# A change to a kernel

A Trainium2 kernel in raw Bass. Each change is traced through the code before it is run; then its result is given, and at the end why.

## The inputs

From the reference program:

~~~python
D_MODEL = 1024
BATCH = 1
SEQ = 512
DEPTH = 2
N_EVEN = (DEPTH + 1) // 2
N_ODD = DEPTH // 2
NORM_EPS = 1e-6
D_FF = 4 * D_MODEL
LRU_WIDTH = D_MODEL // 2
LRU_BLOCKS = 8
LRU_BLOCK = LRU_WIDTH // LRU_BLOCKS
CONV_WIDTH = 4
LRU_C = 8.0
RWKV_WIDTH = D_MODEL // 2
RWKV_HEAD = 64
RWKV_HEADS = RWKV_WIDTH // RWKV_HEAD
DECAY_LORA = 64
AAA_LORA = 64
GATE_LORA = 128
RWKV_LN_EPS = 64e-5
RWKV_COLS = 3 * RWKV_WIDTH + DECAY_LORA + AAA_LORA + GATE_LORA
AB_IN = 2 * LRU_WIDTH + RWKV_COLS
RET_HEADS = 4
RET_QK = D_MODEL
RET_V = 2 * D_MODEL
RET_DK = RET_QK // RET_HEADS
RET_DV = RET_V // RET_HEADS
RET_CHUNK = 128
RET_EPS = 1e-6
ROPE_BASE = 10000.0
RET_IN = 2 * RET_QK + 2 * RET_V
kernel_name = "hybrid_rglru_rwkv7_retention_trunk"
~~~

The reference program's inputs, by name, type and shape:

~~~text
x: float32 [1, 512, 1024]
norm_mix_pre: float32 [2, 1024]
norm_mix_post: float32 [2, 1024]
norm_ffn_pre: float32 [2, 1024]
norm_ffn_post: float32 [2, 1024]
ffn_w_in: float32 [2, 1024, 4096]
ffn_w_out: float32 [2, 4096, 1024]
ab_w_in: float32 [1, 1024, 2816]
ab_w_out: float32 [1, 1024, 1024]
lru_conv_w: float32 [1, 4, 512]
lru_conv_b: float32 [1, 512]
lru_wa: float32 [1, 8, 64, 64]
lru_ba: float32 [1, 512]
lru_wx: float32 [1, 8, 64, 64]
lru_bx: float32 [1, 512]
lru_lambda: float32 [1, 512]
rwkv_mu: float32 [1, 1792]
rwkv_w0: float32 [1, 512]
rwkv_w2: float32 [1, 64, 512]
rwkv_a0: float32 [1, 512]
rwkv_a2: float32 [1, 64, 512]
rwkv_g2: float32 [1, 128, 512]
rwkv_k_k: float32 [1, 512]
rwkv_k_a: float32 [1, 512]
rwkv_r_k: float32 [1, 512]
rwkv_ln_w: float32 [1, 512]
rwkv_ln_b: float32 [1, 512]
ret_w_in: float32 [1, 1024, 6144]
ret_w_out: float32 [1, 2048, 1024]
~~~

## The kernel

This version passes the check below. Parts that the changes do not touch are left out, as marked.

~~~python
from contextlib import ExitStack
import numpy as np
import concourse.bass as bass
from concourse import mybir
F32 = mybir.dt.float32
F32R = mybir.dt.float32r
ALU = mybir.AluOpType
ACT = mybir.ActivationFunctionType
P = 128
D = 1024
T = 512
KT = D // P
TT = T // P
FF = 4 * D
EPS = 1e-6
C = 64
# ... lines 17 to 20 left out
EXP_HALF = float(np.exp(-0.5))
RET_HEADS = 4
RET_DV = 512
CHUNK = 2048
RING = 3
QUARTERS = 4
def in_chunk(pair):
    return 4 * pair if pair else 1
def out_chunk(pair):
# ... lines 30 to 42 stand in the diff
V_LAM = V_MU_LORA + 2
V_MIX = V_LAM + PAIRS
V_ONE = V_MIX + 3 * PAIRS
NVEC = V_ONE + 1
# ... lines 47 to 55 left out
R_COS, R_SIN, R_DECAY = 0, T, 2 * T
NRET = 2 * T + RET_HEADS * T
# ... lines 58 to 77 left out
SERIES_OF = {name: (group, k, len(names.split())) for group, names in SERIES.items()
             for k, name in enumerate(names.split())}
def constants():
# ... lines 81 to 87 left out
    for at, r, k in ((K_D16T, col, row), (K_D16, row, col)):
        c[:, at:at + C] = (r > k) & (r // 16 == k // 16)
# ... lines 90 to 100 left out
    for h in range(RET_HEADS):
# ... lines 102 to 104 left out
class Count:
    def __init__(self):
        self.n = [0] * 8
    def next(self, b):
        self.n[b] += 1
        return self.n[b]
    def now(self, b):
        return self.n[b]
def trunk_kernel(nc, x, weights, pairs, vectors, const, ret_const, last_gain, out):
    with ExitStack() as ctx:
# ... lines 115 to 117 left out
        def S(name):
            name = SERIES_OF.get(name, (name,))[0]
            if name not in sems:
                sems[name] = ctx.enter_context(nc.semaphore(name))
            return sems[name]
        def nth(name, n):
            if name not in SERIES_OF:
                return S(name), n
            _, place, size = SERIES_OF[name]
# ... lines 127 to 130 left out
        fT = nc.alloc_sbuf_tensor_at("fT", [P, TT, D], F32, offset=f_at)
# ... lines 132 to 136 left out
        for i in range(RING):
            at = ring + i * 8 * CHUNK
# ... lines 139 to 183 left out
        S_low, gain_row = ffn("S_low", [4, 4, HALF], F32R), ffn("gain_row", D)
        hT = [h[:, :, t * P:(t + 1) * P] for t in range(TT)]
        S_high = nc.alloc_sbuf_tensor_at("S_high", [P, 4, 4, HALF], F32R, offset=start)
        first_squared = nc.alloc_sbuf_tensor_at("first_squared", [P, 4, T], F32, offset=start + 4 * KT * T)
        S_both = nc.alloc_sbuf_tensor_at("S_both", [P, 4, HALF], F32, offset=ffn.at - 4 * D)
# ... lines 189 to 193 left out
        for i in range(2):
            at = re.at
            over = Place(at)
            qH, kH = over(f"qH{i}", [2, T], F32R), over(f"kH{i}", [2, T], F32R)
            qL, kL = over(f"qL{i}", [2, T], F32R), over(f"kL{i}", [2, T], F32R)
            over = Place(at + 16 * T)
# ... lines 200 to 204 left out
            yv.append(nc.alloc_sbuf_tensor_at(f"yv{i}", [P, 4, T], F32, offset=re.at))
# ... lines 206 to 208 left out
        SC_AT, NSC = [0, 512, 896, 1152], 1280
        SH = re("SH", NSC, F32R)
        Sc = nc.alloc_sbuf_tensor_at("Sc", [P, NSC], F32, offset=re.at)
# ... lines 212 to 215 left out
        bank = [twin[i // 2][:, i % 2 * T:(i % 2 + 1) * T] for i in range(8)]
# ... lines 217 to 229 left out
        def gain(layer, kind, kt):
            i = V_NORM + (layer * 4 + kind) * KT + kt
            return vec[:, i:i + 1]
        def pv(q, pair):
# ... lines 234 to 252 stand in the diff
        def second_half_hi(act, c):
            act.wait_ge(S(f"raw_loaded{c}"), 16)
            nc.scalar.activation(WH[c][:, CHUNK // 2:], raw[c][:, CHUNK // 2:], ACT.Copy).then_inc(S("w_hi"), 1)
        def first_half_lo(dve, c):
            dve.wait_ge(S("half_hi"), c + 1)
            nc.vector.tensor_tensor(WL[c][:, :CHUNK // 2], raw[c][:, :CHUNK // 2], WH[c][:, :CHUNK // 2],
                                    ALU.subtract).then_inc(S("half_lo"), 1)
        def second_half_lo(dve, c):
            dve.wait_ge(S("w_hi"), c + 1)
            nc.vector.tensor_tensor(WL[c][:, CHUNK // 2:], raw[c][:, CHUNK // 2:], WH[c][:, CHUNK // 2:],
                                    ALU.subtract).then_inc(S("w_lo"), 1)
        def split_hi(act, c):
            if c < ALL_CHUNKS:
                i, n = c % RING, size(c)
                act.wait_ge(S(f"raw_loaded{i}"), c // RING * 16 + 16)
                nc.scalar.activation(WH[i][:, :n], raw[i][:, :n], ACT.Copy).then_inc(S("w_hi"), 1)
        def split_lo(dve, c):
            if c < ALL_CHUNKS:
                i, n = c % RING, size(c)
                dve.wait_ge(S("w_hi"), c + 1)
                nc.vector.tensor_tensor(WL[i][:, :n], raw[i][:, :n], WH[i][:, :n], ALU.subtract).then_inc(S("w_lo"), 1)
        def split_halves_hi(act, c, n):
            i, m = c % RING, CHUNK // 2
            act.wait_ge(S(f"raw_loaded{i}"), c // RING * 16 + 16)
            nc.scalar.activation(WH[i][:, :m], raw[i][:, :m], ACT.Copy).then_inc(S("first_hi"), 1)
            nc.scalar.activation(WH[i][:, m:], raw[i][:, m:], ACT.Copy).then_inc(S("w_hi"), 1)
        def split_halves_lo(dve, c, n):
            i, m = c % RING, CHUNK // 2
            dve.wait_ge(S("first_hi"), n + 1)
            nc.vector.tensor_tensor(WL[i][:, :m], raw[i][:, :m], WH[i][:, :m], ALU.subtract)
            dve.wait_ge(S("w_hi"), c + 1)
            nc.vector.tensor_tensor(WL[i][:, m:], raw[i][:, m:], WH[i][:, m:], ALU.subtract).then_inc(S("w_lo"), 1)
        def chunk_ready(pe, c):
            pe.wait_ge(S("w_lo"), c + 1)
        def wtile(c, row, col, width):
            o = row * width + col
            return WH[c % RING][:, o:o + P], WL[c % RING][:, o:o + P]
        def columns(c, j, rows=KT, width=2 * P):
            return [wtile(c, k, j * P, width) for k in range(rows)]
        def units(pe, use, banks, ws, xs, left=0, tile_ready=None, part=None):
            for b in banks if part is None or part[0] == 0 else ():
                n = use.next(b)
                if n > 1:
                    pe.wait_ge(S(f"acc_free{b}"), n - 1)
            for k, (xh, xl) in enumerate(xs):
                if part is not None and not part[0] <= k < part[1]:
# ... lines 299 to 301 left out
                for b, w in zip(banks, ws):
                    wh, wl = w[k]
                    first = k == (part[0] if part else 0) and b == banks[0]
                    mm = pe.matmul(bank[b][:], wh, xh, start=(k == 0), stop=False)
                    if first and left > 0:
                        mm.then_inc(S("chunk_left"), 1)
                    mm = pe.matmul(bank[b][:], wh, xl, start=False, stop=False)
                    if first and left > 1:
                        mm.then_inc(S("chunk_left"), 1)
                    mm = pe.matmul(bank[b][:], wl, xh, start=False, stop=(k == len(xs) - 1))
                    if k == len(xs) - 1:
                        mm.then_inc(S(f"acc_full{b}"), 1)
        def token_sums(pe, b, src, first, last):
# ... lines 315 to 348 left out
        def square_f(act, m, kt, use, b):
            act.wait_ge(S(f"acc_free{b}"), use.next(b))
# ... lines 351 to 378 left out
        def x_low(dve, m, layer, kind, kt):
            dve.wait_ge(S("x_hi"), m * KT + kt + 1)
            nc.vector.scalar_tensor_tensor(XL[:, kt, :], h[:, kt, :], gain(layer, kind, kt), XH[:, kt, :],
                                           ALU.mult, ALU.subtract).then_inc(S("x_lo"), 1)
# ... lines 383 to 434 left out
        def add_to_f(dve, use, b, m, first):
            n = use.next(b)
            dve.wait_ge(S(f"acc_full{b}"), n)
            if first:
                nc.vector.tensor_copy(f[:, m, :], bank[b][:]).then_inc(S(f"acc_free{b}"), 1)
            else:
                nc.vector.tensor_tensor(f[:, m, :], f[:, m, :], bank[b][:], ALU.add).then_inc(S(f"acc_free{b}"), 1)
# ... lines 442 to 447 left out
        def turn_h_act(act, t):
            act.wait_ge(S("h_turned"), t + 1)
            for n in range(2):
                to = hT[t][:, 4 * n:4 * n + 4, :]
                nc.scalar.activation(to, bank[4 + 2 * (t % 2) + n].rearrange("p (k c) -> p k c", c=P), ACT.Copy).then_inc(S("h_by_token"), 1)
        def out_by_token_pe(pe, use, c, done):
            for n, banks in enumerate(TOKEN_BANKS):
                for b in banks:
                    u = use.next(b)
                    if u > 1:
                        pe.wait_ge(S(f"acc_free{b}"), u - 1)
                for half in range(2):
                    cj = c + 4 + 2 * n + half
                    chunk_ready(pe, cj)
                    for t, b in enumerate(banks):
                        tok = slice(t * P, (t + 1) * P)
                        for k in range(4):
                            kt = 4 * half + k
                            if n == 0 and t == 0:
                                pe.wait_ge(S("a_lo"), done + kt + 1)
                            wh, wl = (w[cj % RING][:, k * T:(k + 1) * T] for w in (WH, WL))
                            mm = pe.matmul(bank[b][:], AH[:, kt, tok], wh, start=(kt == 0), stop=False)
                            if t == 0 and k == 0:
                                mm.then_inc(S("chunk_left"), 1)
                            pe.matmul(bank[b][:], AH[:, kt, tok], wl, start=False, stop=False)
                            mm = pe.matmul(bank[b][:], AL[:, kt, tok], wh, start=False, stop=(kt == KT - 1))
                        if half == 1:
                            mm.then_inc(S(f"acc_full{b}"), 1)
        def out_by_token_act(act, use, c, q):
            for n, banks in enumerate(TOKEN_BANKS):
                split_hi(act, c + 6 + 2 * n)
                for t, b in enumerate(banks):
                    u = use.next(b)
                    if q == QUARTERS - 1:
                        act.wait_ge(S(f"acc_free{b}"), u)
                        if n * TT + t >= 2:
                            act.wait_ge(S("token_squares"), n * TT + t - 1)
                        nc.scalar.activation(hn[:, t % 2, :], fT[:, t, n * T:(n + 1) * T], ACT.Square,
# ... lines 486 to 492 left out
        def out_by_token_dve(dve, use, c, q):
            def part(x, t, n):
                return x[:, t, n * T:(n + 1) * T]
            def stored(t):
                dve.wait_ge(S("token_rstd"), t + 1)
                for n in range(2):
                    dve.wait_ge(S("token_term"), n * TT + t + 1)
                    u, at = part(uT, t, n).rearrange("p (k c) -> p k c", c=P), hT[t][:, 4 * n:4 * n + 4, :]
                    nc.vector.scalar_tensor_tensor(at, u, post_rstd[:, t:t + 1], at, ALU.mult, ALU.add).then_inc(S("out_ready"), 1)
            for n, banks in enumerate(TOKEN_BANKS):
                split_lo(dve, c + 6 + 2 * n)
                for t, b in enumerate(banks):
                    u = use.next(b)
                    dve.wait_ge(S(f"acc_full{b}"), u)
                    if q == 0:
                        nc.vector.tensor_copy(part(fT, t, n), bank[b][:]).then_inc(S(f"acc_free{b}"), 1)
                    else:
                        nc.vector.tensor_tensor(part(fT, t, n), part(fT, t, n), bank[b][:],
                                                ALU.add).then_inc(S(f"acc_free{b}"), 1)
                    if q == QUARTERS - 1:
                        dve.wait_ge(S("gain_loaded"), 16)
                        dve.wait_ge(S(f"acc_free{b}"), u)
                        nc.vector.tensor_tensor(part(uT, t, n), part(fT, t, n), gain_row[:, n * T:(n + 1) * T],
# ... lines 516 to 523 left out
                                stored(t - 1)
                            dve.wait_ge(S("token_root"), t + 1)
                            nc.vector.reciprocal(post_rstd[:, t:t + 1],
                                                 post_root[:, t:t + 1]).then_inc(S("token_rstd"), 1)
                    if t == 1:
# ... lines 529 to 536 stand in the diff
                    [(AH[:, 4 + k, early], AL[:, 4 + k, early]) for k in range(4)],
                    [(AH[:, 4 + k, late], AL[:, 4 + k, late]) for k in range(4)],
                    summed(0), summed(1), summed(3), summed(2))
        SEVEN_BANKS = ((4, 5), (6, 7), (0, 1), (2, 3), (4, 5), (2, 3), (4, 5))
        ADDED = (False, False, False, False, True, True, True)
        def seven_pe(pe, use, c, q, done):
            for i, banks in enumerate(SEVEN_BANKS):
                ci = c + 4 + i
                chunk_ready(pe, ci)
                for t, b in enumerate(banks):
# ... lines 547 to 557 stand in the diff
                            mm.then_inc(S("chunk_left"), 1)
# ... lines 559 to 601 stand in the diff
            a12, a22 = squared[:, k % 2, 0:HALF], squared[:, k % 2, HALF:T]
            nc.vector.tensor_tensor(S_both[:, 0, :], a22, a21, ALU.subtract).then_inc(S("s_step"), 1)
            nc.vector.tensor_tensor(S_both[:, 2, :], a11, a21, ALU.subtract).then_inc(S("s_step"), 1)
            dve.wait_ge(S("s_step"), 4 * n + 1)
# ... lines 606 to 647 stand in the diff
                        ws = [columns(cj + k // 2, k % 2) for k in range(4)]
                        ready = x_tiles(pe, m)
                        units(pe, use, range(4), ws, X, 1, ready, (0, 6))
                        pre_sums_pe(pe, m)
# ... lines 652 to 657 left out
                    chunk_ready(pe, cj)
                    for k in range(2):
# ... lines 660 to 662 left out
                        if layer and q == 1 and j < 4 and k:
                            for t in (j, j + 1):
                                if t >= 2:
                                    pe.wait_ge(S("h_by_token"), 2 * t - 2)
                                else:
                                    for b in (4 + 2 * t, 5 + 2 * t):
                                        pe.wait_ge(S(f"acc_free{b}"), use.now(b))
                                turn_h_pe(pe, t)
                if layer:
                    if q == 1:
                        pe.wait_ge(S("h_by_token"), 2 * TT)
                    if q < SEVEN:
# ... lines 675 to 692 stand in the diff
                    else:
                        use.next(b)
                    if j % 2 == 0 and (q or j):
                        split_hi(act, c + j // 2 + 2)
# ... lines 697 to 704 stand in the diff
                post_root_act(act, m)
        def ffn_dve(dve, use, c0, m, layer):
            dve.wait_ge(S("rb_ready"), m + 1)
# ... lines 708 to 714 stand in the diff
                        dve.wait_ge(S(f"acc_full{b}"), u)
                        if j >= 2:
                            dve.wait_ge(S("a_lo"), done + j - 1)
                        nc.vector.scalar_tensor_tensor(relu[:, j % 2, :], bank[b][:], 0.0, rB[:], ALU.max,
# ... lines 719 to 744 stand in the diff
        ROWS = (slice(0, C), slice(C, P))
        def in_bank(name, pair):
            if pair == 0 and name in ("k", "r"):
                return 2 if name == "k" else 7
            return 1 if name in ("r", "v") else 0
        def in_unit(pe, use, name, pair, part=(0, KT)):
# ... lines 751 to 753 left out
            if new and part[0] == 0 and c != 1:
                chunk_ready(pe, c)
            units(pe, use, [in_bank(name, pair)], [columns(c, half, KT, P if name == "ag" else 2 * P)], X,
                  1 if new and part[0] == 0 and (name != "k" or pair == 0) else 0, part=part)
        def in_evac(dve, use, name, pair):
            b = in_bank(name, pair)
            n = use.next(b)
            dve.wait_ge(S(f"acc_full{b}"), n)
# ... lines 762 to 765 left out
            nc.vector.tensor_tensor(dst, bank[b][:], rB[:], ALU.mult).then_inc(S(f"acc_free{b}"), 1)
            dve.wait_ge(S(f"acc_free{b}"), n)
        CH = [(i, par, j) for i in range(NCH // 2) for par in range(2) for j in range(2)]
        def square(half, i):
            at = half * (T // 2) + i * C
            return slice(at, at + C)
        def vectors_to_t(pe, pr, lhsT, rhs, signal, left=0):
            for n, (i, par, j) in enumerate(CH):
                rows, cols = ROWS[j], slice((2 * i + par) * C, (2 * i + par + 1) * C)
                mm = pe.matmul(bank[2 * pr + j][ROWS[par], i * C:(i + 1) * C], lhsT[rows, cols], rhs[rows, cols],
                               start=True, stop=True)
                if left and n == 0:
                    mm.then_inc(S("chunk_left"), 1)
# ... lines 779 to 781 left out
        def two_vectors_to_t(pe, pr, lhsT, rhs, signal):
            for i, par, j in CH:
                rows, cols = ROWS[j], slice((2 * i + par) * C, (2 * i + par + 1) * C)
# ... lines 785 to 799 left out
        def vectors_to_n(pe, b, lhsT, rhs, signal):
            for i, par, j in CH:
                rows, cols = ROWS[j], slice((2 * i + par) * C, (2 * i + par + 1) * C)
# ... lines 803 to 839 left out
        LAST = PAIRS - 1
# ... lines 841 to 846 left out
        def out_units(pe, use, pair, ms=range(KT)):
# ... lines 848 to 927 left out
        def chunks_pe(pe, use, p):
# ... lines 929 to 992 left out
            def over_tokens(c):
                i, par = c // 2, c % 2
                rows = ROWS[par]
                for j in range(2):
                    cols = square(j, i)
                    if c < NCH - 1:
                        to = bank[1 + par][ROWS[j], i * C:(i + 1) * C]
# ... lines 1000 to 1003 left out
                for j in range(2):
                    cols = square(j, i)
                    to = bank[6 + par][ROWS[j], i * C:(i + 1) * C]
# ... lines 1007 to 1013 left out
            for c in range(1, NCH):
# ... lines 1015 to 1026 left out
                if c == 6 and p in FILLED:
                    mm.then_inc(S("chunk_left"), 1)
# ... lines 1029 to 1133 left out
        def shift_mix(dve, p, name):
            U, dst, k = MIXES[name]
            mu = V_MIX + k * PAIRS + p
            nc.vector.tensor_tensor(mixdiff[:], U[:, 0:T], U[:, 1:T + 1], ALU.subtract).then_inc(S(name + "_diff"), 1)
# ... lines 1138 to 1140 left out
        def front_dve(dve, use, p):
# ... lines 1142 to 1163 left out
            def yb_low():
                was("yb_ready", "yb_hi")
                nc.vector.tensor_tensor(yL[(p - 1) % 2][:, 1, :], Zt[:], yH[(p - 1) % 2][:, 1, :],
                                        ALU.subtract).then_inc(S("yb_lo"), 1)
# ... lines 1168 to 1173 left out
            if p == PAIRS:
                last = [out_bank(m, LAST - 1) for m in range(KT)]
# ... lines 1176 to 1190 left out
            nc.vector.tensor_tensor(W[6][:], W[5][:], W[3][:], ALU.subtract).then_inc(S("cumlog_before"), 1)
# ... lines 1192 to 1271 left out
        def ya_low(dve, p):
            dve.wait_ge(*nth("ya_hi", p + 1))
            nc.vector.tensor_tensor(yL[p % 2][:, 0, :], Bt[:], yH[p % 2][:, 0, :], ALU.subtract).then_inc(S("ya_lo"), 1)
        def chunks_dve(dve, use, p):
# ... lines 1276 to 1284 left out
            def copied(dst, pr, name, ready):
                need(name)
                nc.vector.tensor_copy(halves(dst), of_twin(pr)).then_inc(S(ready), 1)
# ... lines 1288 to 1295 left out
            copied(W[10], 3, "m2_t", "m2_ts")
# ... lines 1297 to 1312 left out
            copied(W[1], 1, "po_t", "po_ts")
# ... lines 1314 to 1321 left out
            copied(W[9], 3, "w2", "w2_s")
# ... lines 1323 to 1335 left out
            if p:
                split_lo(dve, 4 * p + 5)
        def chunks_pool(pool, p):
            pool.wait_ge(*nth("nt", p + 1))
# ... lines 1340 to 1345 stand in the diff
                pool.dma_start(pp[(p + 1) % 2][:], pairs[p + 1]).then_inc(S(f"pp_loaded{(p + 1) % 2}"), 16)
        def mixers_ab(eng, use, front, chunks):
            for p in range(PAIRS):
                front(eng, use, p)
# ... lines 1350 to 1353 left out
        def last_out_act(act, use):
            for m in range(KT):
                square_f(act, 0, m, use, out_bank(m, LAST))
            split_hi(act, FFN0_CHUNK + 1)
            post_root_act(act, 0)
        def last_out_dve(dve, use):
# ... lines 1360 to 1363 left out
            split_lo(dve, FFN0_CHUNK + 1)
        def ab_uses(use):
            for j in range(2):
                use.next(j)
            for p in range(PAIRS):
                for name in UNITS:
                    use.next(in_bank(name, p))
                for m in range(KT if p else 0):
                    use.next(out_bank(m, p - 1))
        def ret_out_banks(hd):
            return [2, 3, 4, 5, 0, 1, 6, 7] if hd == RET_LAST else [2, 3, 4, 5] * 2
        def ret_pe(pe, use, m):
            for hd in range(RET_HEADS):
# ... lines 1377 to 1381 left out
                if hd == 0:
                    chunk_ready(pe, c + 1)
# ... lines 1384 to 1390 left out
                else:
                    chunk_ready(pe, c)
                    units(pe, use, [0, 1], cols[0:2], X, 1)
                    chunk_ready(pe, c + 1)
# ... lines 1395 to 1398 left out
                    for b in (2, 3, 4, 5):
                        pe.wait_ge(S(f"acc_free{b}"), use.now(b))
                for half in range(2):
                    cv = c + 2 + half
                    chunk_ready(pe, cv)
                    for k in range(4):
                        kt = half * 4 + k
                        wh, wl = (w[cv % RING][:, k * T:(k + 1) * T] for w in (WH, WL))
                        for t in range(TT):
                            tok = slice(t * P, (t + 1) * P)
                            mm = pe.matmul(bank[2 + t][:], XH[:, kt, tok], wh, start=(kt == 0), stop=False)
                            if k == 0 and t == 0:
                                mm.then_inc(S("chunk_left"), 1)
                            mm = pe.matmul(bank[2 + t][:], XH[:, kt, tok], wl, start=False, stop=False)
                            if k == 0 and t == 0 and half == 0 and hd == 0:
                                mm.then_inc(S("chunk_left"), 1)
# ... lines 1415 to 1434 left out
                for E in range(4):
                    dv = slice(E * P, (E + 1) * P)
                    for J in range(TT):
                        to, at = bank[2 + E][:, J * P:], slice(SC_AT[J], SC_AT[J] + T - J * P)
# ... lines 1439 to 1442 left out
                        mm = pe.matmul(to, VL[:, J, dv], SH[:, at], start=False, stop=(J == TT - 1),
                                       skip_group_check=True)
# ... lines 1445 to 1457 left out
                banks = ret_out_banks(hd)
# ... lines 1459 to 1481 left out
        def ret_act(act, use, m):
            for hd in range(RET_HEADS):
# ... lines 1484 to 1502 left out
                def gate(E):
                    act.wait_ge(S(f"acc_free{E % 2}"), use.next(E % 2))
                    nc.scalar.activation(sg[:, E, :], sg[:, E, :], ACT.Silu).then_inc(S("silu"), 1)
                gate(0)
                for J in range(TT):
                    at = slice(SC_AT[J], SC_AT[J] + T - J * P)
                    act.wait_ge(S("decayed"), n4 + J + 1)
                    nc.scalar.activation(SH[:, at], Sc[:, at], ACT.Copy).then_inc(S("s_hi"), 1)
# ... lines 1511 to 1539 left out
        def ret_dve(dve, use, m):
# ... lines 1541 to 1546 left out
            for hd in range(RET_HEADS):
# ... lines 1548 to 1552 left out
                def qk_low(i):
                    for k in range(2):
                        dve.wait_ge(S("qk_hi"), n4 + 2 * i + k + 1)
                        nc.vector.tensor_tensor(qkL[here][i][:, k, :], qk[here][i][:, k, :], qkH[here][i][:, k, :],
                                                ALU.subtract).then_inc(S("qk_lo"), 1)
                for i, dst in enumerate(qk[here]):
                    b = 6 * i
                    n0, n1 = use.next(b), use.next(b + 1)
                    dve.wait_ge(S(f"acc_full{b}"), n0)
                    dve.wait_ge(S(f"acc_full{b + 1}"), n1)
# ... lines 1563 to 1567 left out
                    nc.vector.tensor_tensor(rt[:, 2, :], two[:], cos, ALU.mult).then_inc(S(f"acc_free{b + 1}"), 1)
                    nc.vector.tensor_tensor(rt[:, 3, :], one[:], sin, ALU.mult).then_inc(S(f"acc_free{b}"), 1)
                    dve.wait_ge(S(f"acc_free{b + 1}"), n1)
                    dve.wait_ge(S(f"acc_free{b}"), n0)
                    nc.vector.tensor_tensor(dst[:, 0, :], rt[:, 0, :], rt[:, 1, :], ALU.subtract).then_inc(S("qk_rotated"), 1)
# ... lines 1573 to 1579 left out
                for t in range(TT):
                    dve.wait_ge(S("v_hi"), n4 + t + 1)
                    nc.vector.scalar_tensor_tensor(VL[:, t, :], bank[2 + t][:], pre_rstd[:, t:t + 1], VH[:, t, :],
                                                   ALU.mult, ALU.subtract).then_inc(S("v_lo"), 1)
                def gate_out(E):
                    n = use.next(E % 2)
                    dve.wait_ge(S(f"acc_full{E % 2}"), n)
                    nc.vector.tensor_tensor(sg[:, E, :], bank[E % 2][:], rB[:],
                                            ALU.mult).then_inc(S(f"acc_free{E % 2}"), 1)
                gate_out(0)
                for J in range(TT):
                    dve.wait_ge(S("scores"), n4 + J + 1)
                    at = R_DECAY + T * hd
                    nc.vector.tensor_tensor(Sc[:, SC_AT[J]:SC_AT[J] + T - J * P], bank[2 + J][:, 0:T - J * P],
                                            rc[:, at:at + T - J * P], ALU.mult).then_inc(S("decayed"), 1)
                for J in range(TT):
                    at = slice(SC_AT[J], SC_AT[J] + T - J * P)
                    dve.wait_ge(S("s_hi"), n4 + J + 1)
                    nc.vector.tensor_tensor(SL[:, at], Sc[:, at], SH[:, at], ALU.subtract).then_inc(S("s_lo"), 1)
# ... lines 1599 to 1615 left out
                for E in range(5):
# ... lines 1617 to 1620 left out
                    if E:
                        dve.wait_ge(S("y_hi"), n4 + E)
                        nc.vector.tensor_tensor(BL[here][:, E - 1, :], yv[here][:, E - 1, :], BH[here][:, E - 1, :],
                                                ALU.subtract).then_inc(S("y_lo"), 1)
# ... lines 1625 to 1627 left out
                banks = ret_out_banks(hd)
                for j in range(KT):
                    add_to_f(dve, use, banks[j], j, hd == 1)
# ... lines 1631 to 1642 left out
        def _(sync):
            sync.dma_start(vec[:], vectors).then_inc(S("vec_loaded"), 16)
            H = CHUNK // 2
            for j in range(4):
                sync.dma_start(h[:, 2 * j:2 * j + 2, :], x[j * 2 * P:(j + 1) * 2 * P, :].rearrange("(k p) t -> p k t", p=P)
                               ).then_inc(S(f"x_loaded{j}"), 16)
                if j == 0:
                    sync.dma_start(raw[0][:, :H], weights[0][:, :H]).then_inc(S("half_loaded0"), 16)
                if j == 1:
                    sync.dma_start(raw[0][:, H:], weights[0][:, H:]).then_inc(S("raw_loaded0"), 16)
            sync.dma_start(raw[1][:, :H], weights[1][:, :H]).then_inc(S("half_loaded1"), 16)
            sync.dma_start(raw[1][:, H:], weights[1][:, H:]).then_inc(S("raw_loaded1"), 16)
            sync.dma_start(cst[:], const).then_inc(S("const_loaded"), 16)
# ... lines 1656 to 1663 stand in the diff
                    sync.wait_ge(S("out_ready"), 2 * t + n + 1)
                    to = out[t * P:(t + 1) * P, n * T:(n + 1) * T].rearrange("p (k c) -> p k c", c=P)
                    sync.dma_start(to, hT[t][:, 4 * n:4 * n + 4, :]).then_inc(S("out_stored"), 16)
            sync.wait_ge(S("out_stored"), 2 * TT * 16)
        @program.gpsimd
        def _(pool):
# ... lines 1670 to 1676 left out
            for p in range(2):
                pool.dma_start(pp[p][:], pairs[p]).then_inc(S(f"pp_loaded{p}"), 16)
            for p in range(PAIRS):
                front_pool(pool, p)
# ... lines 1681 to 1693 stand in the diff
                        pool.wait_ge(S("ysq_ready"), 4 * hd + 2)
                        nc.gpsimd.tensor_tensor(sum_a, ysq[:, 0, :], ysq[:, 1, :], ALU.add).then_inc(S("ysq_summed"), 1)
# ... lines 1696 to 1701 stand in the diff
            pe.wait_ge(S("zeros_ready"), 1)
            for _ in range(7):
                pe.matmul(bank[7][:], rB[:, 0:P], rB[:], start=True, stop=True)
            pe.wait_ge(S("vec_loaded"), 16)
# ... lines 1706 to 1709 left out
            chunk_ready(pe, 0)
# ... lines 1711 to 1716 left out
            ffn_pe(pe, use, FFN0_CHUNK, 1, 0)
            ret_pe(pe, use, 2)
            ffn_pe(pe, use, FFN1_CHUNK, 3, 1)
        @program.scalar
        def _(act):
# ... lines 1722 to 1747 left out
            for m, run, c0, layer, kind in ((1, ffn_act, FFN0_CHUNK, 0, 2), (2, ret_act, RET_CHUNK0, 1, 0),
                                            (3, ffn_act, FFN1_CHUNK, 1, 2)):
                pre_tiles_act(act, m, layer, kind)
                split_hi(act, c0 + 2)
# ... lines 1752 to 1755 left out
                else:
                    ffn_act(act, use, c0, m, layer)
        @program.vector
        def _(dve):
# ... lines 1760 to 1767 left out
            def step(ins):
                ins.then_inc(S("sp_step"), 1)
# ... lines 1770 to 1811 left out
            for j, (U, dst) in enumerate(((Ur, lora), (Uk, gate_in))):
                n = use.next(j)
                dve.wait_ge(S(f"acc_full{j}"), n)
                V.tensor_tensor(U[:, 1:], bank[j][:], rB[:], ALU.mult).then_inc(S(f"acc_free{j}"), 1)
                dve.wait_ge(S(f"acc_free{j}"), n)
                if j:
                    dve.wait_ge(S("lora_mixed"), 1)
                V.tensor_tensor(mixdiff[:], U[:, 0:T], U[:, 1:T + 1], ALU.subtract).then_inc(S("lora_diff"), 1)
# ... lines 1820 to 1826 left out
            for m, c0, layer, kind, post, pre in ((1, FFN0_CHUNK, 0, 2, (0, 3), (1, 0)), (2, RET_CHUNK0, 1, 0, (1, 1), (1, 2)),
                                                  (3, FFN1_CHUNK, 1, 2, None, None)):
                pre_sums_dve(dve, m)
                split_lo(dve, c0 + 2)
# ... lines 1831 to 1833 left out
                else:
                    ffn_dve(dve, use, c0, m, layer)
# ... lines 1836 to 1841 left out
def weight_stream(a):
    s = lambda at, n: slice(at, at + n)
    every = slice(None)
# ... lines 1845 to 1861 left out
        pair_out(p)
    def mlp(layer):
        w1, w2 = a["ffn_w_in"][layer], a["ffn_w_out"][layer]
        for q in range(QUARTERS):
# ... lines 1866 to 1872 stand in the diff
    mlp(0)
    r_in, r_out = a["ret_w_in"][0], a["ret_w_out"][0]
    def ret_out(hd, half):
        chunks.append(tile_rows(r_out, s(hd * T, T), s(half * T, T)))
    for hd in range(RET_HEADS):
# ... lines 1878 to 1889 left out
def pair_tables(a):
    out = []
    for p in range(PAIRS):
        s = slice(p * P, (p + 1) * P)
# ... lines 1894 to 1908 left out
def kernel(**inputs):
# ... lines 1910 to 1913 left out
    arrays = {
        "x_fm": np.ascontiguousarray(a["x"][0].T),
        "weights": np.ascontiguousarray(weight_stream(a)),
# ... lines 1917 to 1923 left out
    args = [nc.dram_tensor(k, v.shape, F32, kind="ExternalInput").ap() for k, v in arrays.items()]
    out = nc.dram_tensor("out_tm", (T, D), F32, kind="ExternalOutput").ap()
# ... lines 1926 to 1928 left out
~~~

## The check

Each version is built for the chip and then run in the instruction-level simulator with its race detector on. The run must end, and the outputs must be finite and agree with the reference within bounds. A version can fail by a data race, a semaphore race, a deadlock, NaN or inf, wrong values, a read of memory that it has not written, or a refusal by the build. The simulator fills memory that was never written with NaN and refuses most reads of bytes that still belong to an earlier tile. The race detector takes semaphore waits and drains, with what follows from them, as order. Queue order serves between TensorE's matmuls and transposes, except in the row-tile case below; on another engine it does not order a compute instruction's write after an earlier compute instruction's read, whatever the distance. It also counts as data races, when nothing orders them, two engines on one PSUM bank and 32-partition quadrant, reads included; two matmuls from different row tiles of one tiling mode into one bank and quadrant; and two Pool instructions in which different Q7 cores both read or both write the same 16 partitions, the cores being counted from each operand's start partition. A wait on an engine's compute instruction covers its earlier compute instructions. Most reads of SBUF or PSUM bytes last written under another tensor's name are refused, padding included.

## Change 1, to the kernel above

~~~diff
--- before.py
+++ after.py
@@ -30,13 +30,14 @@
     return 7 + 4 * pair if pair + 1 < PAIRS else 16
 AG_CHUNKS = [in_chunk(pair) + 2 for pair in range(PAIRS)]
 FFN0_CHUNK = 17
-RET_CHUNK0 = FFN0_CHUNK + 8 * QUARTERS
+SEVEN = 3
+RET_CHUNK0 = FFN0_CHUNK + 11 * SEVEN + 8
 RET_AT = [RET_CHUNK0 + c for c in (0, 6, 14, 22)]
 RET_LAST = RET_HEADS - 1
 FFN1_CHUNK = RET_CHUNK0 + 8 * RET_HEADS
-SEVEN = 3
-FFN1_AT = [FFN1_CHUNK + 11 * q for q in range(SEVEN + 1)]
-ALL_CHUNKS = FFN1_AT[SEVEN] + 8
+FFN_AT = [[at + 11 * q for q in range(QUARTERS)] for at in (FFN0_CHUNK, FFN1_CHUNK)]
+ALL_CHUNKS = FFN_AT[1][SEVEN] + 8
+STORED = (FFN0_CHUNK, FFN0_CHUNK + 8 * QUARTERS + 8 * RET_HEADS)
 HALF = T // 2
 V_NORM = 0
 V_MU_LORA = 2 * 4 * KT
@@ -234,19 +235,20 @@
             return pp[pair % 2][:, q:q + 1]
         def size(c):
             return CHUNK // 2 if c in AG_CHUNKS else CHUNK
-        sums_of_blocks = nc.dram_tensor("sums_of_blocks", (SEVEN, 4, P, CHUNK), F32).ap()
+        sums_of_blocks = nc.dram_tensor("sums_of_blocks", (2 * SEVEN, 4, P, CHUNK), F32).ap()
         FACTORS = ((0, False), (1, False), (1, True), (0, True), (3, True), (3, False), (2, True))
         def chunk_source(c):
-            if c < FFN1_CHUNK:
-                return weights[c][:, :size(c)]
-            q = min((c - FFN1_CHUNK) // 11, SEVEN)
-            i = c - FFN1_AT[q]
-            if q < SEVEN and i >= 4:
-                k, is_sum = FACTORS[i - 4]
-                if is_sum:
-                    return sums_of_blocks[q, k]
-                i = 4 + k
-            return weights[FFN1_CHUNK + 8 * q + i]
+            for layer in range(2):
+                if FFN_AT[layer][0] <= c < FFN_AT[layer][SEVEN] + 8:
+                    q = min((c - FFN_AT[layer][0]) // 11, SEVEN)
+                    i = c - FFN_AT[layer][q]
+                    if q < SEVEN and i >= 4:
+                        k, is_sum = FACTORS[i - 4]
+                        if is_sum:
+                            return sums_of_blocks[SEVEN * layer + q, k]
+                        i = 4 + k
+                    return weights[STORED[layer] + 8 * q + i]
+            return weights[c if c < FFN0_CHUNK else c - RET_CHUNK0 + FFN0_CHUNK + 8 * QUARTERS][:, :size(c)]
         def first_half_hi(act, c):
             act.wait_ge(S(f"half_loaded{c}"), 16)
             nc.scalar.activation(WH[c][:, :CHUNK // 2], raw[c][:, :CHUNK // 2], ACT.Copy).then_inc(S("half_hi"), 1)
@@ -529,8 +531,8 @@
                         split_lo(dve, c + 7 + 2 * n)
             if q == QUARTERS - 1:
                 stored(TT - 1)
-        def blocks_of(q, t):
-            early, late = slice(t * P, (t + 1) * P), slice(HALF + t * P, HALF + (t + 1) * P)
+        def blocks_of(early):
+            late = slice(HALF + early.start, HALF + early.stop)
             def summed(i):
                 return [(S_high[:, i, k, early], S_low[:, i, k, early]) for k in range(4)]
             return ([(AH[:, k, early], AL[:, k, early]) for k in range(4)],
@@ -547,11 +549,9 @@
                     u = use.next(b)
                     if u > 1:
                         pe.wait_ge(S(f"acc_free{b}"), u - 1)
-                    for k, (xh, xl) in enumerate(blocks_of(q, t)[i]):
-                        if t == 0 and i < 2:
-                            pe.wait_ge(S("a_lo"), done + 4 * i + k + 1)
-                        if t == 0 and i == 3:
-                            pe.wait_ge(S("sums_lo"), 4 * q + k + 1)
+                    for k, (xh, xl) in enumerate(blocks_of(slice(t * P, (t + 1) * P))[i]):
+                        if t == 0:
+                            block_ready(pe, i, k, SEVEN + q, done)
                         wh, wl = (w[ci % RING][:, k * T:(k + 1) * T] for w in (WH, WL))
                         mm = pe.matmul(bank[b][:], xh, wh, start=(k == 0 and not ADDED[i]), stop=False, skip_group_check=True)
                         if t == 0 and k == 0:
@@ -559,43 +559,76 @@
                         pe.matmul(bank[b][:], xh, wl, start=False, stop=False, skip_group_check=True)
                         mm = pe.matmul(bank[b][:], xl, wh, start=False, stop=(k == 3), skip_group_check=True)
                     mm.then_inc(S(f"acc_full{b}"), 1)
-        def seven_act(act, use, c, q):
+        def block_ready(pe, i, k, g, done):
+            if i < 2:
+                pe.wait_ge(S("a_lo"), done + 4 * i + k + 1)
+            if i == 3:
+                pe.wait_ge(S("sums_lo"), 4 * g + k + 1)
+        def seven_by_feature_pe(pe, use, c, q, done):
             for i, banks in enumerate(SEVEN_BANKS):
-                split_halves_hi(act, c + 6 + i, 7 * q + i)
+                ci = c + 4 + i
+                chunk_ready(pe, ci)
+                for n, b in enumerate(banks):
+                    u = use.next(b)
+                    if u > 1:
+                        pe.wait_ge(S(f"acc_free{b}"), u - 1)
+                    for o in range(2):
+                        to, j = bank[b][:, o * HALF:(o + 1) * HALF], 2 * n + o
+                        for k, (xh, xl) in enumerate(blocks_of(slice(0, HALF))[i]):
+                            if j == 0:
+                                block_ready(pe, i, k, q, done)
+                            wh, wl = wtile(ci, k, j * P, T)
+                            mm = pe.matmul(to, wh, xh, start=(k == 0 and o == 0 and not ADDED[i]), stop=False, skip_group_check=True)
+                            if j == 0 and k == 0:
+                                mm.then_inc(S("chunk_left"), 1)
+                            pe.matmul(to, wh, xl, start=False, stop=False, skip_group_check=True)
+                            mm = pe.matmul(to, wl, xh, start=False, stop=(k == 3), skip_group_check=True)
+                    mm.then_inc(S(f"acc_full{b}"), 1)
+        def seven_act(act, use, c, g):
+            for i, banks in enumerate(SEVEN_BANKS):
+                split_halves_hi(act, c + 6 + i, 7 * g + i)
                 for b in banks:
                     use.next(b)
                 if i == 0:
-                    sums_high(act, q, 3)
-        def sums_high(act, q, k):
-            act.wait_ge(S("s_step"), 16 * q + 4 * k + 4)
+                    sums_high(act, g, 3)
+        def sums_high(act, g, k):
+            act.wait_ge(S("s_step"), 16 * g + 4 * k + 4)
             nc.scalar.activation(S_high[:, :, k, :], S_both[:], ACT.Copy).then_inc(S("sums_hi"), 1)
-        def sums_low(dve, q, k):
-            dve.wait_ge(S("sums_hi"), 4 * q + k + 1)
+        def sums_low(dve, g, k):
+            dve.wait_ge(S("sums_hi"), 4 * g + k + 1)
             nc.vector.tensor_tensor(S_low[:, :, k, :], S_both[:], S_high[:, :, k, :], ALU.subtract).then_inc(S("sums_lo"), 1)
         ADDENDS = (((0, 0, 1),), ((0, 0, 1),), ((1, 0, 1),), ((1, 1, -1),), ((0, 1, -1),), ((0, 1, -1),), ((1, 0, 1), (1, 1, -1)))
         added = {}
-        def seven_dve(dve, use, c, q):
+        def after_added(dve, layer, tokens, outputs, n):
+            last = added.get((layer, tokens, outputs, n))
+            if last:
+                dve.wait_ge(S(f"acc_free{last[0]}"), last[1])
+            return last
+        def seven_dve(dve, use, c, q, layer):
+            g = SEVEN * layer + q
             for i, banks in enumerate(SEVEN_BANKS):
-                split_halves_lo(dve, c + 6 + i, 7 * q + i)
+                split_halves_lo(dve, c + 6 + i, 7 * g + i)
                 if i == 1:
-                    sums_low(dve, q, 3)
-                for t, b in enumerate(banks):
+                    sums_low(dve, g, 3)
+                for n, b in enumerate(banks):
                     u = use.next(b)
                     dve.wait_ge(S(f"acc_full{b}"), u)
                     for tokens, outputs, sign in ADDENDS[i]:
-                        to = fT[:, 2 * tokens + t, outputs * T:(outputs + 1) * T]
-                        last = added.get((tokens, outputs, t))
-                        added[tokens, outputs, t] = b, u
-                        if last:
-                            dve.wait_ge(S(f"acc_free{last[0]}"), last[1])
-                        if not last:
-                            ins = nc.vector.tensor_scalar(to, bank[b][:], float(sign), None, ALU.mult)
+                        if layer:
+                            to, block = fT[:, 2 * tokens + n, outputs * T:(outputs + 1) * T], bank[b][:]
                         else:
-                            ins = nc.vector.tensor_tensor(to, to, bank[b][:], ALU.add if sign > 0 else ALU.subtract)
+                            at = 4 * outputs + 2 * n
+                            to = f[:, at:at + 2, tokens * HALF:(tokens + 1) * HALF]
+                            block = bank[b].rearrange("p (o t) -> p o t", o=2)
+                        if not after_added(dve, layer, tokens, outputs, n):
+                            ins = nc.vector.tensor_scalar(to, block, float(sign), None, ALU.mult)
+                        else:
+                            ins = nc.vector.tensor_tensor(to, to, block, ALU.add if sign > 0 else ALU.subtract)
+                        added[layer, tokens, outputs, n] = b, u
                     ins.then_inc(S(f"acc_free{b}"), 1)
-        def activation_sums(dve, q, k):
-            n = 4 * q + k
-            dve.wait_ge(S("a_square"), 8 * QUARTERS + 8 * q + 4 + k + 1)
+        def activation_sums(dve, g, k, done):
+            n = 4 * g + k
+            dve.wait_ge(S("a_square"), done + 4 + k + 1)
             if n:
                 dve.wait_ge(S("sums_lo"), n)
             a11, a21 = first_squared[:, k, 0:HALF], first_squared[:, k, HALF:T]
@@ -606,42 +639,27 @@
             nc.vector.scalar_tensor_tensor(S_both[:, 1, :], S_both[:, 0, :], -1.0, a11, ALU.mult, ALU.subtract).then_inc(S("s_step"), 1)
             dve.wait_ge(S("s_step"), 4 * n + 3)
             nc.vector.scalar_tensor_tensor(S_both[:, 3, :], a12, -1.0, S_both[:, 1, :], ALU.mult, ALU.subtract).then_inc(S("s_step"), 1)
-        def weight_sums(pool):
-            def b(q, k):
-                return weights[FFN1_CHUNK + 8 * q + 4 + k]
-            def copied(q, to, frm):
-                pool.dma_start(sums_of_blocks[q, to], frm).then_inc(S("sums_copied"), 16)
-            def added(q, to, frm):
-                pool.dma_start(sums_of_blocks[q, to], frm, accum_op=ALU.add, max_dma_last_dim=4 * CHUNK).then_inc(S("sums_added"), 16)
-            pool.wait_ge(S("a_lo"), 2)
-            for q in range(SEVEN):
-                copied(q, 0, b(q, 0))
-                copied(q, 2, b(q, 2))
-            pool.wait_ge(S("sums_copied"), 16 * 2 * SEVEN)
-            for q in range(SEVEN):
-                added(q, 0, b(q, 2))
-                added(q, 2, b(q, 3))
-            pool.wait_ge(S("sums_added"), 16 * 2 * SEVEN)
-            for q in range(SEVEN):
-                copied(q, 3, sums_of_blocks[q, 2])
-            pool.wait_ge(S("sums_copied"), 16 * 3 * SEVEN)
-            for q in range(SEVEN):
-                added(q, 3, b(q, 0))
-            pool.wait_ge(S("sums_added"), 16 * 3 * SEVEN)
-            for q in range(SEVEN):
-                copied(q, 1, sums_of_blocks[q, 3])
-            pool.wait_ge(S("sums_copied"), 16 * 4 * SEVEN)
-            for q in range(SEVEN):
-                added(q, 1, b(q, 1))
+        WEIGHT_SUMS = tuple((g, to, k) for g in range(2 * SEVEN) for to, k in ((0, 0), (0, 2), (2, 2), (2, 3), (3, None), (3, 0), (1, None), (1, 1)))
+        def weight_sum_step(pool, n):
+            g, to, k = WEIGHT_SUMS[n]
+            if n:
+                pool.wait_ge(S("sums_moved"), 16 * n)
+            at, to_sum = STORED[g // SEVEN] + 8 * (g % SEVEN) + 4, sums_of_blocks[g, to]
+            if k is None:
+                pool.dma_start(to_sum, sums_of_blocks[g, 2 if to == 3 else 3]).then_inc(S("sums_moved"), 16)
+            elif n % 8 in (0, 2):
+                pool.dma_start(to_sum, weights[at + k]).then_inc(S("sums_moved"), 16)
+            else:
+                pool.dma_start(to_sum, weights[at + k], accum_op=ALU.add, max_dma_last_dim=4 * CHUNK).then_inc(S("sums_moved"), 16)
         def quarter_at(c0, layer, q):
-            return FFN1_AT[q] if layer else c0 + 8 * q
+            return FFN_AT[layer][q]
         def ffn_pe(pe, use, c0, m, layer):
             for q in range(QUARTERS):
                 done = 8 * QUARTERS * layer + 8 * q
                 c = quarter_at(c0, layer, q)
                 def a_tile(kt):
                     pe.wait_ge(S("a_lo"), done + kt + 1)
-                for j in range(0, 8 if layer else 16, 2):
+                for j in range(0, 8 if layer or q < SEVEN else 16, 2):
                     cj = c + j // 2
                     if q == 0 and j == 0:
                         chunk_ready(pe, cj + 1)
@@ -675,18 +693,20 @@
                         seven_pe(pe, use, c, q, done)
                     else:
                         out_by_token_pe(pe, use, c, done)
+                elif q < SEVEN:
+                    seven_by_feature_pe(pe, use, c, q, done)
             if not layer:
                 post_norm_pe(pe, m)
         def ffn_act(act, use, c0, m, layer):
             for q in range(QUARTERS):
                 c = quarter_at(c0, layer, q)
-                for j in range(8 if layer else 16):
+                for j in range(8 if layer or q < SEVEN else 16):
                     b = j % 4
-                    if layer and q < SEVEN and j > 4:
-                        sums_high(act, q, j - 5)
+                    if q < SEVEN and j > 4:
+                        sums_high(act, SEVEN * layer + q, j - 5)
                     if j < 8:
                         act.wait_ge(S(f"acc_free{b}"), use.next(b))
-                        n = HALF if layer and q < SEVEN and j < 4 else T
+                        n = HALF if q < SEVEN and j < 4 else T
                         nc.scalar.activation(AH[:, j, :n], relu[:, j % 2, :n], ACT.Square).then_inc(S("a_hi"), 1)
                     elif q == QUARTERS - 1:
                         square_f(act, m, j - 8, use, b)
@@ -697,8 +717,8 @@
                     if layer and q == 1 and j in (1, 3):
                         turn_h_act(act, j - 1)
                         turn_h_act(act, j)
-                if layer and q < SEVEN:
-                    seven_act(act, use, c, q)
+                if q < SEVEN:
+                    seven_act(act, use, c, SEVEN * layer + q)
                 elif layer:
                     out_by_token_act(act, use, c, q)
             if not layer:
@@ -708,7 +728,8 @@
             for q in range(QUARTERS):
                 done = 8 * QUARTERS * layer + 8 * q
                 c = quarter_at(c0, layer, q)
-                for j in range(8 if layer else 16):
+                g, seven = SEVEN * layer + q, q < SEVEN
+                for j in range(8 if layer or seven else 16):
                     b = j % 4
                     if j < 8:
                         u = use.next(b)
@@ -719,26 +740,28 @@
                                                        ALU.mult).then_inc(S(f"acc_free{b}"), 1)
                         dve.wait_ge(S(f"acc_free{b}"), u)
                         n, square = T, squared[:, j % 2, :]
-                        if layer and q < SEVEN and j < 4:
+                        if seven and j < 4:
                             n, square = HALF, first_squared[:, j, :]
-                        if layer and q + j // 6:
-                            dve.wait_ge(S("s_step"), 16 * min(q, SEVEN) + (4 * (j - 5) if j >= 6 and q < SEVEN else 0))
+                        if g + j // 6:
+                            dve.wait_ge(S("s_step"), 16 * g + (4 * (j - 5) if j >= 6 and seven else 0))
                         nc.vector.tensor_tensor(square, relu[:, j % 2, :], relu[:, j % 2, :], ALU.mult).then_inc(S("a_square"), 1)
                         dve.wait_ge(S("a_square"), done + j + 1)
                         dve.wait_ge(S("a_hi"), done + j + 1)
                         nc.vector.tensor_tensor(AL[:, j, :n], square[:, :n], AH[:, j, :n], ALU.subtract).then_inc(S("a_lo"), 1)
-                        if layer and q < SEVEN and j > 4:
-                            sums_low(dve, q, j - 5)
-                        if layer and q < SEVEN and j >= 4:
-                            activation_sums(dve, q, j - 4)
+                        if seven and j > 4:
+                            sums_low(dve, g, j - 5)
+                        if seven and j >= 4:
+                            activation_sums(dve, g, j - 4, done)
                     else:
+                        for tokens in range(2):
+                            after_added(dve, layer, tokens, (j - 8) // 4, (j - 8) % 4 // 2)
                         add_to_f(dve, use, b, j - 8, q == 0)
                         if q == QUARTERS - 1 and j in (12, 14):
                             post_sum_dve(dve, m, j // 2 - 6)
                     if j % 2 == 0 and (q or j):
                         split_lo(dve, c + j // 2 + 2)
-                if layer and q < SEVEN:
-                    seven_dve(dve, use, c, q)
+                if seven:
+                    seven_dve(dve, use, c, q, layer)
                 elif layer:
                     out_by_token_dve(dve, use, c, q)
         UNITS = {"k": (0, 1), "r": (0, 0), "v": (1, 0), "ax": (1, 1), "ag": (2, 0)}
@@ -1340,6 +1363,8 @@
             nc.gpsimd.tensor_tensor(chunked(W[3]), chunked(W[0]), table(K_EYE2), ALU.add).then_inc(S("nt_i"), 1)
             pool.wait_ge(*nth("nt_n", p + 1))
             nc.gpsimd.tensor_tensor(chunked(W[4]), chunked(W[4]), table(K_EYE2), ALU.add).then_inc(S("e1"), 1)
+            for n in range(6 * p, 6 * p + 6):
+                weight_sum_step(pool, n)
         def front_pool(pool, p):
             if p and p + 1 < PAIRS:
                 pool.wait_ge(*nth("y_affine", p))
@@ -1656,8 +1681,9 @@
             for c in range(2, ALL_CHUNKS):
                 if c >= RING:
                     sync.wait_ge(S("chunk_left"), c - RING + 2)
-                if c == FFN1_CHUNK:
-                    sync.wait_ge(S("sums_added"), 16 * 4 * SEVEN)
+                for g in range(2 * SEVEN):
+                    if c == FFN_AT[g // SEVEN][g % SEVEN] + 4:
+                        sync.wait_ge(S("sums_moved"), 16 * 8 * (g + 1))
                 sync.dma_start(raw[c % RING][:, :size(c)], chunk_source(c)).then_inc(S(f"raw_loaded{c % RING}"), 16)
             for t in range(TT):
                 for n in range(2):
@@ -1681,13 +1707,13 @@
                 chunks_pool(pool, p)
             for m in range(3):
                 if m == 1:
-                    weight_sums(pool)
+                    pool.wait_ge(S("a_lo"), 2)
                     pool.dma_start(rc[:], ret_const).then_inc(S("rc_loaded"), 16)
                 post_sum_pool(pool, m)
                 residual_pool(pool, m)
                 pre_sums_pool(pool, m + 1)
                 if m == 2:
-                    pool.wait_ge(S("sums_lo"), 4 * SEVEN)
+                    pool.wait_ge(S("sums_lo"), 4 * 2 * SEVEN)
                     pool.dma_start(gain_row[:], last_gain).then_inc(S("gain_loaded"), 16)
                 if m == 1:
                     for hd in range(RET_HEADS):
@@ -1696,6 +1722,8 @@
                         pool.wait_ge(S("ysq_ready"), 4 * hd + 3)
                         pool.wait_ge(S("ysq_summed"), 2 * hd + 1)
                         nc.gpsimd.tensor_tensor(sum_a, sum_a, ysq[:, 0, :], ALU.add).then_inc(S("ysq_summed"), 1)
+                        for n in range(6 * hd, 6 * hd + 6):
+                            weight_sum_step(pool, 8 * SEVEN + n)
         @program.tensor
         def _(pe):
             use = Count()
@@ -1866,7 +1894,7 @@
             for j in range(4):
                 chunks.append(tile_rows(w1, every, s(q * D + j * 2 * P, 2 * P)))
             for j in range(4):
-                if layer:
+                if layer or q < SEVEN:
                     chunks.append(tile_rows(w2, s(q * D + j % 2 * T, T), s(j // 2 * T, T)))
                 else:
                     chunks.append(tile_rows(w2, s(q * D, D), s(j * 2 * P, 2 * P)))
~~~

### Trace

1. Hunks in order.
- Chunk constants: `RET_CHUNK0 = FFN0_CHUNK + 11*SEVEN + 8`, `FFN_AT`, `STORED`.
- `sums_of_blocks` grows to 6 groups; `chunk_source` is rewritten.
- `blocks_of(early)`, `block_ready`, new `seven_by_feature_pe` on banks 0 to 7.
- `seven_act`/`seven_dve`/`sums_*`/`activation_sums` indexed by g; `after_added`; layer 0 adds into `f`.
- `weight_sums` becomes `weight_sum_step` on semaphore `sums_moved`.
- `ffn_pe`/`ffn_act`/`ffn_dve`: layer 0 quarters 0 to 2 take the seven-product path, so `S_high`, `first_squared`, `S_low`, `S_both` come alive in layer 0.
- Pool: steps in `chunks_pool` and in the retention loop, the `rc` load, and the gain wait at `sums_lo` 24.
- Sync waits on `sums_moved`; layer 0's `w2` chunks of quarters 0 to 2 are stored as T by T blocks.

2. Chunk numbers. FFN0 holds 41 chunks, 17 to 57. RET starts at 58, FFN1 at 90, and ALL_CHUNKS = 123+8 = 131. Stored weights: FFN0 17 to 48, retention 49 to 80, FFN1 81; `STORED[1]` = 17+32+32 = 81. For c = 58 the index is 58-58+17+32 = 49. For c = 50 (q = 3), i = 0 gives 17+24 = 41. Correct.

3. Weight sums. Steps n%8: 0 copies b0, 1 adds b2, 2 copies b2 to slot 2, 3 adds b3, 4 copies slot 2 to 3, 5 adds b0, 6 copies slot 3 to 1, 7 adds b1. These are the old formulas. Is an accumulate beside another access to its bytes? Each step waits for `16*n`, the complete total so far, which the Trainium skill's DMA page asks for. Four pairs give steps 0 to 23, four heads 24 to 47. Sync waits 128*(g+1); step 8(g+1) cannot start before that, so no other increment meets the wait. Chunk 94 is requested only after chunk 92 has begun, and Pool does not depend on it. No cycle.

4. Split counts. q = 0: chunk c+2 is split before, j = 2, 4, 6 give c+3 to c+5, seven gives c+6 to c+12. q = 1 starts at c+11 with its c+2. q = 3 from c = 50 gives 52 to 59, ending at retention's first two. `first_hi` runs to 7*5+6+1 = 42 on both engines. `chunk_left` gets one increment per i (j==0, k==0). Closed.

5. PSUM flags in `seven_by_feature_pe`. For o = 0, k = 0, start clears the bank's bits. For o = 1 the first matmul has start False and finds clear bits, so it overwrites. For i = 4 bank 4 holds set bits in both halves and accumulates on product 0. The Trainium skill's PSUM page gives exactly this. `acc_full` comes after both halves, and PE waits `acc_free` u-1 before refilling. No bank conflict in these lines.

6. Shapes. `wtile(ci, k, j*P, T)` reads k*512+j*128, matching the 512-column block. `f[:, at:at+2, 256 tokens]` and `bank[b].rearrange(o=2)` are both [128, 2, 256]. One PSUM input per Vector instruction. Legal.

7. Adds into `f`. Does the second add see the first? `after_added` waits on `acc_free` of the last writer. For i = 6 the first addend has no increment, but the second one on the same engine does. In q = 3, m = 5 maps to outputs 1, n 0, for both token halves, before `add_to_f`. Closed.

8. Activation sums. g = 0: j = 6 waits `s_step` 4, j = 7 waits 8. Layer 0 q = 3 waits 48. Layer 1 q = 0 has g = 3 and waits 48. `sums_lo` reaches 12 in layer 0; layer 1 waits 4*(3+q)+k+1. `sums_high(g,3)` comes after i = 0, `sums_low(g,3)` at i = 1, PE needs it at i = 3. No deadlock.

9. PE against AH. ACT writes AH[:, j] of q+1 only after `acc_free` of a bank PE filled after the seven products of q. Ordered. Late halves of AH for k below 4 are unwritten until q = 3, and `blocks_of` reads only early ones there.

10. Bytes that become live in layer 0. `S_high` is 16 KiB at `start`, `first_squared` 8 KiB behind it, `S_low` 16 KiB, and `S_both` shares `gain_row`'s 4 KiB. Does anything else live there during FFN0? A tensor live in FFN0 but dead in FFN1 is `rc`: `pool.dma_start(rc[:], ret_const)` is issued after `a_lo` 2 and read all through retention. It is 3072 fp32, 12 KiB. Its allocation is left out.

11. Can `rc` be disjoint? Live during FFN0 per partition: ring at least 3*8*2048 = 49152; h 16384; f 16384; XH and XL 32768; AH and AL 32768; relu and squared 8192; S_high 16384; first_squared 8192; S_low 16384; S_both 4096. The sum is 200704. With rc 12288 it is 212992, exactly 208 KiB. `rB` (2048) and `vec` (V_LAM 66, PAIRS 4, NVEC 83, so 332 bytes) come on top. The Trainium skill's SBUF page gives about 208 KiB usable after the descriptor scratch that Pool's DMAs use. On that limit something must share bytes, and of the 212992 bytes counted only `rc` was free to share with the sum buffers before this change. A smaller scratch would undo the argument; that line is left out.

12. If shared, what orders them? Pool waits only `a_lo` 2, which comes at j = 1 of q = 0. DVE then writes `first_squared` for j = 2, 3, `S_both` from j = 4, and ACT writes `S_high`, with no wait on `rc_loaded`. The old version used these tensors only in layer 1, after retention's last read of `rc`. The gain load did get its wait raised to 24; the `rc` load got none on the sums. The DMA and these writes would be unordered, and retention would also find table bytes overwritten.

13. Weighing. Chunk arithmetic, weight sums, PSUM flags and semaphore counts all close. The remaining danger is `rc` landing under sum buffers now live in layer 0. The byte total points to an overlap without proving it, since the placement is left out. If it holds, the unordered DMA write against DVE or ACT writes in quarter 0 is met before any wrong table value. The forecast is a data race, with a pass still quite possible.

Verdict before the run: it fails with a data race (chance of passing: 45 in 100).

### Result

The version failed with a data race.

~~~text
RaceCondition: Single-core race (core 0)
WRITE(S_both_113) without proper synchronization with prior op WRITE(rc_140) that updates rc_loaded to 16, but this WRITE only waited on rc_loaded >= 0. The prior op is SDMA packets on SWDGE queue 0 (qPoolDynamic) engines 0,1,2,3,4,5,6,7,8,9,10,11,12,13,14,15 (#28 on engine 0).
Prior Instruction I-539 :  PL DMACopy wait:S[a_lo]>=2 out=[dt.float32@rc_140_set:[[3072, 128], [1, 3072]]] in=[dt.float32@ret_const_set:[[3072, 128], [1, 3072]]] queue=qPoolDynamic mode=Copy oob_is_err=True cce_op=AluOpType.bypass single_packet=False ant_dge_precooked=False  update:S[rc_loaded]+=16
Current Instruction I-11858 : DVE TensorTensor wait:S[a_square]>=5 out=[dt.float32@S_both_113_set:[[1024, 128], [1, 256]]] in=[dt.float32@squared_108_set+256:[[1024, 128], [1, 256]], dt.float32@first_squared_112_set+256:[[2048, 128], [1, 256]]] op=AluOpType.subtract  update:S[s_step]++1
~~~

## Trying a fix

Step 12 found it: I-539, the `rc` load, waits only `a_lo` 2; I-11858 writes `S_both` unordered against `rc_loaded`. The load must follow all layer 0 sum-buffer use, including PE's likely overlapped `S_low` reads. `a_lo` 25, quarter 3's first, covers that; `sums_lo` 12 would not.

~~~diff
--- before.py
+++ after.py
@@ -1708,5 +1708,5 @@
             for m in range(3):
                 if m == 1:
-                    pool.wait_ge(S("a_lo"), 2)
+                    pool.wait_ge(S("a_lo"), 8 * SEVEN + 1)
                     pool.dma_start(rc[:], ret_const).then_inc(S("rc_loaded"), 16)
                 post_sum_pool(pool, m)
~~~

The 25th `a_lo` follows `acc_full0` of quarter 3, which PE raises after all seven products of quarter 2; DVE's own waits on `sums_hi` bring in ACT. Quarter 3 touches no sum buffer. DVE reaches 25 without later Pool work, so no cycle appears. The load still precedes Pool's retention work. Left-out placements of other tensors over `S_high` or `first_squared`, or a left-out bank use, could hide a second fault; a pass is likelier. Chance of passing: 77 in 100.

The patched version passed the check.

The pass confirms that waiting for `a_lo` 25 orders the load after layer 0's use of `S_both`; it was not run on a chip. This cures the fault. It gives up the load's overlap with quarters 0 to 2. The forecast's warning of a hidden fault did not come about. That PE's `S_low` reads lie under `rc` stays a guess at a left-out placement. No other printed line needs the same mend.

## Why change 1 failed

Buffers that share bytes must take turns on those bytes: a write into one must be ordered after every other instruction's last use of the other's contents there, and, where a DMA wrote those, after that DMA's completion at its full count. Here the load had to wait until layer 0's use of the sums had ended, because retention reads the table later; a wait for `rc_loaded` before the sums would have ordered the two writes and still left the table overwritten. Before the change only layer 1, after retention, wrote the sums, so an early load was safe. A chip would be harmed too: the load can overwrite sums, or the sums can overwrite retention's table.

The trace in hindsight. Steps 10 to 12 decided it. Steps 10 and 11 rested on left-out allocations: the sum, recounted, is 200704 + 12288 = 212992 bytes, exactly 208 KiB before `rB` and `vec`. The result settles that doubt, since `rc` and `S_both` do overlap. Step 12 named the write from j = 4 that was met first. Whether `first_squared`, `S_high` or `S_low` also lie under `rc` stays open, and the table corruption that step 12 predicts was not seen in a run.

To carry over. When a change makes scratch buffers live in an earlier phase, list what else uses their bytes in that phase, DMA prefetches included. Check that each such load is ordered after the scratch's last use, writes included, or that the load has completed and its data has had its last read before the scratch is written.
